# A change to a kernel

A Trainium2 kernel in Tile for eight cores. Each change is traced through the code before it is run; then its result is given, and at the end why.

## The inputs

From the reference program:

~~~python
D_MODEL = 2048
BATCH = 1
SEQ = 256
DEPTH = 1
D_MIX = D_MODEL
D_ATTN = D_MIX // 2
D_SSM = D_MIX - D_ATTN
HEAD_DIM = 128
N_HEADS = D_ATTN // HEAD_DIM
N_KV = 2
HEADS_PER_KV = N_HEADS // N_KV
D_KV = N_KV * HEAD_DIM
CMP_LEN = 32
CMP_STRIDE = 16
CMP_HIDDEN = HEAD_DIM
SEL_BLOCK = 64
N_SELECT = 16
WINDOW = 512
WIN_Q_BLOCK = 128
SEL_Q_BLOCK = 32
N_BUCKETS = 32
MAX_DISTANCE = 128
SSM_GROUP = 16
SSM_GROUPS = D_SSM // SSM_GROUP
SSM_STATE = 64
D_FF = 5632
EPS = 1e-6
N_IN = D_ATTN + 6 * D_KV + 3 * N_HEADS + D_SSM
NEG = -1e30
kernel_name = "hymba_nsa_s5_macaron_block"
~~~

The reference program's inputs, by name, type and shape, before any split over the cores:

~~~text
x: bfloat16 [1, 256, 2048]
ffn1_norm: bfloat16 [1, 2048]
ffn1_w1: bfloat16 [1, 2048, 5632]
ffn1_w3: bfloat16 [1, 2048, 5632]
ffn1_w2: bfloat16 [1, 5632, 2048]
mix_norm: bfloat16 [1, 2048]
w_in: bfloat16 [1, 2048, 3608]
cmp_pe_k: bfloat16 [1, 32, 128]
cmp_w1_k: bfloat16 [1, 4096, 128]
cmp_b1_k: bfloat16 [1, 128]
cmp_w2_k: bfloat16 [1, 128, 128]
cmp_pe_v: bfloat16 [1, 32, 128]
cmp_w1_v: bfloat16 [1, 4096, 128]
cmp_b1_v: bfloat16 [1, 128]
cmp_w2_v: bfloat16 [1, 128, 128]
rel_bias: bfloat16 [32, 8]
ssm_lam_re: bfloat16 [1, 64, 64]
ssm_lam_im: bfloat16 [1, 64, 64]
ssm_log_step: bfloat16 [1, 64]
ssm_b_re: bfloat16 [1, 64, 64, 16]
ssm_b_im: bfloat16 [1, 64, 64, 16]
ssm_c_re: bfloat16 [1, 64, 16, 64]
ssm_c_im: bfloat16 [1, 64, 16, 64]
ssm_d: bfloat16 [1, 1024]
glu_w: bfloat16 [1, 1024, 1024]
glu_b: bfloat16 [1, 1024]
w_out: bfloat16 [1, 2048, 2048]
ffn2_norm: bfloat16 [1, 2048]
ffn2_w1: bfloat16 [1, 2048, 5632]
ffn2_w3: bfloat16 [1, 2048, 5632]
ffn2_w2: bfloat16 [1, 5632, 2048]
final_norm: bfloat16 [2048]
~~~

## The kernel

This version passes the check below. Parts that the changes do not touch are left out, as marked.

~~~python
import math
import ml_dtypes
import numpy as np
import concourse.bass as bass
from concourse import mybir
BF = mybir.dt.bfloat16
HF = mybir.dt.float16
F32 = mybir.dt.float32
ACT = mybir.ActivationFunctionType
ALU = mybir.AluOpType
AX = mybir.AxisListType
MESH = ("core_a", "core_b", "hbm")
NH = 2
T = 256 // NH
EPS = 1e-6
PS = 2.0 ** -6
NEG = -1e30
MAGIC = 12582912.0
GC = math.sqrt(2.0 / math.pi)
L = 8
C = 32
Cn = C // NH
def input_shard_spec():
    col3 = (None, None, MESH)
    return {
        "ffn1_w1": col3, "ffn1_w3": col3, "ffn1_w2": (None, MESH, None),
        "ffn2_w1": col3, "ffn2_w3": col3, "ffn2_w2": (None, MESH, None),
        "mix_norm": (None, MESH), "ffn2_norm": (None, MESH), "final_norm": (MESH,),
        "rel_bias": (None, MESH),
        "ssm_lam_re": (None, MESH, None), "ssm_lam_im": (None, MESH, None),
# ... lines 31 to 35 left out
def _buckets():
    d = np.arange(256)
    nf = np.maximum(d, 1).astype(np.float32)
    large = 16 + (np.log(nf / np.float32(16)) / np.float32(math.log(8.0)) * np.float32(16)).astype(np.int32)
    large = np.minimum(large, 31)
    return np.where(d < 16, d, large)
def _consts():
    idn = np.eye(128, dtype=np.float32)
# ... lines 44 to 54 left out
    b = ml_dtypes.bfloat16
    return idn.astype(b), cst.astype(b), oh.astype(b)
def kernel(tc, ins, outs):
    nc = tc.nc
    V, S, G, PE, Q = nc.vector, nc.scalar, nc.gpsimd, nc.tensor, nc.sync
# ... lines 60 to 63 left out
    oh_d = nc.inline_tensor(oh_np, "oh_tab")
    pid = Q.partition_id()
    pG = pid // 4
    pj = pid % 4
    vG = V.partition_id() // 4
    P = tc.tile_pool
    with P(name="w", bufs=1) as wp, P(name="a", bufs=1) as ap, P(name="tmp", bufs=1) as tp, \
            P(name="psA", bufs=4, space=bass.MemoryType.PSUM) as psA, \
            P(name="psB", bufs=4, space=bass.MemoryType.PSUM) as psB, \
            P(name="dr", bufs=1, space=bass.MemoryType.DRAM) as dp:
        def pa(shape, dt=F32, tag="A"):
            pool = psA if tag == "A" else psB
            return pool.tile(shape, dt, tag=tag, name="ps" + tag)
        hr = range(NH)
        rs = [ap.tile([128, 8, 256], HF, name=f"rs{h}") for h in hr]
        hg = [ap.tile([128, 8, 256], HF, name=f"hg{h}") for h in hr]
        ss1 = [ap.tile([128, 8, 1], F32, name=f"ss1_{h}") for h in hr]
        ss2 = [ap.tile([128, 8, 1], F32, name=f"ss2_{h}") for h in hr]
        ss3 = [ap.tile([128, 8, 1], F32, name=f"ss3_{h}") for h in hr]
        nbs = [(0, 7), (7, 8)]
        kvall = [ap.tile([128, 8, T], HF, name=f"kvall{h}") for h in hr]
        cpall = [ap.tile([128, 8, 2 * nbs[h][1]], F32, name=f"cpall{h}") for h in hr]
        yall = [ap.tile([128, 8, T], BF, name=f"yall{h}") for h in hr]
        aall = [ap.tile([128, 8, T], HF, name=f"aall{h}") for h in hr]
        sall = [ap.tile([128, 8, T], BF, name=f"sall{h}") for h in hr]
        shared = []
        for grp in (rs, hg, ss1, ss2, ss3, kvall, cpall, yall, aall, sall):
            shared += [t[:] for t in grp]
        with tc.collective(replica_groups=[list(range(8))], shared_outs=shared, sems=13 * NH) as cc, \
                tc.manual_schedule():
            semi = [0]
            def send(dst, src, **kw):
                s = cc.sems[semi[0]]
                semi[0] += 1
                inc = cc.remote_dma_broadcast_einops(dst, src, remote_sem=s, **kw)
                cc.wait_inc(s, inc, acquire=[dst])
            def bcast(dst, src):
                f = " ".join("abc"[:len(src.shape) - 1])
                send(dst, src, repeat=f"R p {f} -> S p R {f}")
            def a2a(dst, src):
                send(dst, src, rearrange="R p S f -> S p R f")
            dmas = []
            def ld(o, i, depth=0):
                d = Q.dma_start(out=o, in_=i)
                if depth:
                    tc.add_manual_dep(d.ins, dmas[-depth].ins.name,
                                      mybir.DependencyInfo(mybir.DependencyClass.Sync, mybir.DependencyReason.DATA),
                                      reason="load queue depth")
                dmas.append(d)
            idb = ap.tile([128, 128], BF, name="idb")
            idf = ap.tile([128, 128], F32, name="idf")
            idh = ap.tile([128, 128], HF, name="idh")
            onesf = ap.tile([128, 128], F32, name="onesf")
            onesb = ap.tile([128, 1], BF, name="onesb")
            mhalf = ap.tile([128, 2], F32, name="mhalf")
            cst = ap.tile([128, 297], BF, name="cst")
            jb = cst[:, 0:128]
            xoT = ap.tile([128, 2, 256], F32, name="xoT")
            h1 = ap.tile([128, 2, 256], F32, name="h1")
            R1 = ap.tile([128, 256], F32, name="R1")
            hid1 = ap.tile([128, 6, 256], HF, name="hid1")
            wu = wp.tile([128, 16, 128], BF, name="wu")
            wkv = wp.tile([128, 16, 128], BF, name="wkv")
            wc = wp.tile([128, 16, 67], BF, name="wc")
            wq = wp.tile([128, 16, 128], BF, name="wq")
            ep_ctx = P(name="early", bufs=1)
            ep = ep_ctx.__enter__()
            xr = ep.tile([128, 2, 2048], BF, name="xr")
            g1r = ep.tile([16, 128], BF, name="g1r")
            b1b = ap.tile([128, 2], BF, name="b1b")
            cw2 = ap.tile([128, 2, 128], BF, name="cw2")
            gm = ap.tile([128, 2, 2], BF, name="gm")
            gfb = ap.tile([128, 256], BF, name="gfb")
            lam = ep.tile([128, 2, 4], BF, name="lam")
            lsb = ep.tile([128, 4], BF, name="lsb")
            bcz = ep.tile([128, 2, 4, 2, 16], BF, name="bcz")
            cl = ep.tile([128, 2, 2, 64], BF, name="cl")
            dcol = ap.tile([128, 2], BF, name="dcol")
            rb = ap.tile([33, 1], BF, name="rb")
            ohb = ep.tile([33, 512], BF, name="ohb")
            xo = ep.tile([128, 2, 256], BF, name="xo")
# ... lines 145 to 148 left out
            G.memset(rb[:], NEG)
            xv = ins["x"][0].rearrange("(a p) c -> p a c", p=128)
            def w13_tiles(sfx):
                return (wp.tile([128, 16, 768], BF, name="w13a" + sfx, tag="w13a"),
                        wp.tile([128, 16, 640], BF, name="w13b" + sfx, tag="w13b"))
            def w13_loads(w, n1, n3):
                v1 = ins[n1][0].rearrange("(j p) c -> p j c", p=128)
                v3 = ins[n3][0].rearrange("(j p) c -> p j c", p=128)
                res = [[], []]
                for kc in range(4):
                    ks = slice(kc * 4, kc * 4 + 4)
                    res[0].append([(w[0][:, ks, 0:384], v1[:, ks, 0:384]), (w[0][:, ks, 384:768], v3[:, ks, 0:384])])
                    res[1].append([(w[1][:, ks, 0:320], v1[:, ks, 384:704]), (w[1][:, ks, 384:640], v3[:, ks, 384:640])])
                res[1][0].insert(0, (w[1][:, :, 320:384], v3[:, :, 640:704]))
                return res
            def wsl(w, k, i, b):
                if i < 3:
                    return w[0][:, k, b * 384 + i * 128:b * 384 + i * 128 + 128]
                if i < 5:
                    return w[1][:, k, b * 384 + (i - 3) * 128:b * 384 + (i - 3) * 128 + 128]
                return w[1][:, k, 256:384]
            def w2_tiles(sfx):
                return [wp.tile([128, 2048], BF, name=f"w2_{i}{sfx}", tag=f"w2_{i}") for i in range(6)]
            def w2_load(w2, nm, depth):
                for i in range(6):
                    n = 128 if i < 5 else 64
                    ld(w2[i][0:n, :], ins[nm][0, i * 128:i * 128 + n, :], depth)
            w13 = w13_tiles("x")
            l1 = w13_loads(w13, "ffn1_w1", "ffn1_w3")
            w2 = w2_tiles("x")
            def small(o, i):
                G.dma_start(out=o, in_=i)
            for a, nm in enumerate(("re", "im")):
                small(lam[:, a, :], ins["ssm_lam_" + nm][0].rearrange("(m two) p -> (two p) m", two=2))
            for two in range(2):
                sl = slice(64 * two, 64 * two + 64)
                small(lsb[sl, :], ins["ssm_log_step"][0].rearrange("(m two) -> two m", two=2)[two, :].partition_broadcast(64))
            for two in range(2):
                sl = slice(64 * two, 64 * two + 64)
                for a, nm in enumerate(("re", "im")):
                    small(bcz[sl, a, :, two, :], ins["ssm_b_" + nm][0].rearrange("(m two) p h -> two p m h", two=2)[two])
            small(rb[0:32, :], ins["rel_bias"][:, :])
            small(ohb[:], oh_d[:, :])
            small(dcol[:, 0:1], ins["ssm_d"].rearrange("o f -> f o"))
            small(dcol[:, 1:2], ins["glu_b"].rearrange("o f -> f o"))
            for a, nm in enumerate(("mix_norm", "ffn2_norm")):
                small(gm[:, a, :], ins[nm][0].rearrange("(m p) -> p m", p=128))
            for a, nm in enumerate(("k", "v")):
                small(b1b[:, a:a + 1], ins["cmp_b1_" + nm].rearrange("o f -> f o"))
            ld(idb[:], id_d[:, :])
            ld(g1r[:], ins["ffn1_norm"][0].rearrange("(j p) -> j p", p=128))
            ld(xr[:, :, 0:512], xv[:, :, 0:512])
            ld(xr[:, :, 512:1024], xv[:, :, 512:1024])
            ld(cst[:], cst_d[:, :])
            for kc in range(4):
                for o, i in l1[0][kc]:
                    ld(o, i, 4)
                if kc < 2:
                    ld(xr[:, :, (kc + 2) * 512:(kc + 3) * 512], xv[:, :, (kc + 2) * 512:(kc + 3) * 512], 3)
                if kc == 1:
                    for a, nm in enumerate(("re", "im")):
                        clv = ins["ssm_c_" + nm][0].rearrange("g h p -> (g h) p")
                        ld(cl[:, a, :, :], clv.unsqueeze(1).broadcast_to([128, 2, 64]), 3)
            for kc in range(4):
                for o, i in l1[1][kc]:
                    ld(o, i, 4)
            ld(xo[:], xv[:, :, bass.ds(pid * 256, 256)], 3)
            for a, nm in enumerate(("k", "v")):
                ld(cw2[:, a, :], ins["cmp_w2_" + nm][0], 3)
            ld(gfb[:], ins["final_norm"][:].partition_broadcast(128), 3)
            w2_load(w2, "ffn1_w2", 3)
            win = ins["w_in"][0].rearrange("(j p) c -> p j c", p=128)
            for q_ in range(2):
                ks = slice(8 * q_, 8 * q_ + 8)
                ld(wu[:, ks, :], win[:, ks, bass.ds(2584 + pid * 128, 128)], 3)
            for q_ in range(2):
                ks = slice(8 * q_, 8 * q_ + 8)
                ld(wkv[:, ks, :], win[:, ks, bass.ds(1536 + pj * 256 + pG * 128, 128)], 3)
            ld(wc[:, :, 0:32], win[:, :, bass.ds(1024 + pG * 128 + pj * 32, 32)], 3)
            ld(wc[:, :, 32:64], win[:, :, bass.ds(1280 + pG * 128 + pj * 32, 32)], 3)
            ld(wc[:, :, 64:67], win[:, :, bass.ds(2560 + pid * 3, 3)], 3)
            for q_ in range(2):
                ks = slice(8 * q_, 8 * q_ + 8)
                ld(wq[:, ks, :], win[:, ks, bass.ds(pid * 128, 128)], 3)
            def rstd_from(ssq, n):
                ms = tp.tile([128, n], F32, name="ms", tag="ms", bufs=2)
                V.tensor_scalar(ms[:], ssq, PS * PS / 2048.0, PS * PS * EPS, ALU.mult, ALU.add)
                r = tp.tile([128, n], F32, name="rs", tag="rs", bufs=2)
                G.tensor_tensor(r[:], ms[:], mhalf[:, 0:n], op=ALU.pow)
                return r
            def bcast_rows(r, n, R, c0):
                ps = pa([128, n * 128], F32)
                for i in range(n):
                    dg = tp.tile([128, 128], F32, name="dg", tag="dg", bufs=2)
                    V.tensor_scalar(dg[:], idf[:], r[:, i:i + 1], None, ALU.mult)
                    PE.matmul(ps[:, i * 128:(i + 1) * 128], onesf[:], dg[:], start=True, stop=True)
                S.copy(R[:, c0:c0 + n * 128], ps[:])
            def hid_evict(psg, psu, Rg, Ru, dst, n, w):
                g_ = tp.tile([128, 256], F32, name="g_", tag="g_", bufs=2)
                V.tensor_tensor(g_[0:n, 0:w], psg, Rg, op=ALU.mult)
                th = tp.tile([128, 256], F32, name="th", tag="th", bufs=2)
                S.activation(th[0:n, 0:w], g_[0:n, 0:w], ACT.Tanh, scale=0.5)
                u_ = tp.tile([128, 256], F32, name="u_", tag="u_", bufs=2)
                V.scalar_tensor_tensor(u_[0:n, 0:w], psu, PS, Ru, ALU.mult, ALU.mult)
                V.scalar_tensor_tensor(g_[0:n, 0:w], th[0:n, 0:w], 1.0, g_[0:n, 0:w], ALU.add, ALU.mult)
                V.tensor_tensor(dst, g_[0:n, 0:w], u_[0:n, 0:w], op=ALU.mult)
# ... lines 255 to 258 left out
            g1 = ap.tile([128, 16], F32, name="g1")
            V.tensor_scalar(g1[:], g1ps[:], PS, None, ALU.mult)
            xT = ep.tile([128, 16, 256], HF, name="xT")
            def xtrans(c):
                for kq in (2 * c, 2 * c + 1):
                    ps = pa([128, 2, 256], BF)
                    for k in range(2):
                        for tt in range(2):
                            PE.transpose(ps[:, k, tt * 128:tt * 128 + 128], xr[:, tt, (kq * 2 + k) * 128:(kq * 2 + k + 1) * 128], idb[:])
                    if kq % 2 == 0 or c >= 2:
                        V.tensor_tensor(xT[:, kq * 2:kq * 2 + 2, :], ps[:],
                                        g1[:, kq * 2:kq * 2 + 2].unsqueeze(2).broadcast_to([128, 2, 256]), op=ALU.mult)
                    else:
                        for k in range(2):
                            S.activation(xT[:, kq * 2 + k, :], ps[:, k, :], ACT.Copy, scale=g1[:, kq * 2 + k:kq * 2 + k + 1])
            sq0 = tp.tile([128, 2], F32, name="sq0")
            R0 = R1
            def xstats():
                for tt in range(2):
                    junk = ep.tile([128, 2048], BF, name="junk", tag="jk")
                    S.activation(junk[:], xr[:, tt, :], ACT.Square, accum_out=sq0[:, tt:tt + 1])
                return rstd_from(sq0[:], 2)
            def up1(accs, tiles, ks, korder=True):
                def mm(k, a_, i):
                    for b in range(2 if i < 5 else 1):
                        PE.matmul(a_[:, b * 256:(b + 1) * 256], wsl(w13, k, i, b), xT[:, k, :],
                                  start=(k == 0 and b == 0), stop=(k == 15 and (b == 1 or i == 5)))
                if korder:
                    for k in ks:
                        for a_, i in zip(accs, tiles):
                            mm(k, a_, i)
                else:
                    for a_, i in zip(accs, tiles):
                        for k in ks:
                            mm(k, a_, i)
            def hid1_evict(a_, i):
                if i < 5:
                    hid_evict(a_[:, 0:256], a_[:, 256:512], R0[:], R0[:], hid1[:, i, :], 128, 256)
                else:
                    hid_evict(a_[0:64, 0:256], a_[64:128, 0:256], R0[0:64, :], R0[64:128, :], hid1[0:64, 5, :], 64, 256)
            dcf = ap.tile([128, 2], F32, name="dcf")
            H = ap.tile([128, 384], BF, name="H")
            cmask = ap.tile([128, 15], F32, name="cmask")
            A = ap.tile([128, 2, 9, 4], F32, name="Apow")
            Gn = ap.tile([128, 2, 9, 128], BF, name="Gn")
            ET = ap.tile([128, 2, 8, 128], BF, name="ET")
            Kd = ap.tile([128, 8, 128], BF, name="Kd")
            cosR = ap.tile([128, NH, 4, Cn], F32, name="cosR")
            sO = ap.tile([128, 2, NH, 4, Cn], F32, name="sO")
            rho = ap.tile([128, 2, 4, Cn], F32, name="rho")
            gmf = ap.tile([128, 2, 2], F32, name="gmf")
            def prep():
                def t4(name, n=4):
                    return ep.tile([128, n], F32, name=name)
                lamf = ep.tile([128, 2, 4], F32, name="lamf")
# ... lines 314 to 320 left out
                magn = ep.tile([128, 9, 4], F32, name="magn")
                V.tensor_tensor(magn[:], zz[:].unsqueeze(1).broadcast_to([128, 9, 4]), cst[:, 256:265].unsqueeze(2).broadcast_to([128, 9, 4]), op=ALU.mult)
                S.activation(magn[:], magn[:], ACT.Exp)
                tz, e1, e2 = t4("tz"), t4("e1"), t4("e2")
                S.activation(tz[:], zz[:], ACT.Tanh, scale=0.5)
                mult = cst[:, 256:297].unsqueeze(2).broadcast_to([128, 41, 4])
                vv = ep.tile([128, 41, 4], F32, name="vv")
                V.tensor_tensor(vv[:], thn[:].unsqueeze(1).broadcast_to([128, 41, 4]), mult, op=ALU.mult)
                trig = ep.tile([128, 3, 41, 4], F32, name="trig")
                rnd = ep.tile([128, 41, 4], F32, name="rnd")
                for a, (sc, of) in enumerate(((1.0, 0.0), (1.0, 0.25), (0.5, 0.0))):
                    va = ep.tile([128, 41, 4], F32, name="va", tag="va", bufs=2)
# ... lines 333 to 361 left out
                Bb = ep.tile([128, 2, 4, 32], F32, name="Bb")
                bt = ep.tile([128, 4, 32], F32, name="bt")
                frb = fre[:].unsqueeze(2).broadcast_to([128, 4, 32])
                fib = fim[:].unsqueeze(2).broadcast_to([128, 4, 32])
                for a in range(2):
                    V.tensor_tensor(Bb[:, a], bf_[:, a], frb, op=ALU.mult)
                    V.tensor_tensor(bt[:], bf_[:, 1 - a], fib, op=ALU.mult)
                    V.tensor_tensor(Bb[:, a], Bb[:, a], bt[:], op=(ALU.subtract if a == 0 else ALU.add))
                Bbb = ep.tile([128, 2, 128], BF, name="Bbb")
                V.tensor_copy(Bbb[:], Bb[:].rearrange("p a m x -> p a (m x)"))
                yield
                Cm = ep.tile([128, 2, 4, 32], F32, name="Cm")
                for a in range(2):
                    ps = pa([128, 128], BF)
                    PE.transpose(ps[:], cl[:, a, :, :].rearrange("p t x -> p (t x)"), idb[:])
                    V.tensor_tensor(Cm[:, a].rearrange("p m x -> p (m x)"), ps[:], cst[:, 128:256], op=ALU.mult)
                Cn2 = ep.tile([128, 4, 32], F32, name="Cn2")
                V.tensor_scalar(Cn2[:], Cm[:, 1], -1.0, None, ALU.mult)
                En = ep.tile([128, 2, 8, 128], BF, name="En", tag="jk")
                def cpow(E, dst, n0, n, X, nch, tg, conj=False):
                    for q0 in range(n0, n, nch):
                        q1 = min(n, q0 + nch)
                        shp = [128, q1 - q0, 4, 32]
                        Ar = A[:, 0, q0:q1, :].unsqueeze(3).broadcast_to(shp)
                        Ai = A[:, 1, q0:q1, :].unsqueeze(3).broadcast_to(shp)
                        Xr = X[:, 0].unsqueeze(1).broadcast_to(shp)
                        Xi = X[:, 1].unsqueeze(1).broadcast_to(shp)
                        t1 = ep.tile(shp, F32, name="t1", tag="cp1" + tg)
                        t2 = ep.tile(shp, F32, name="t2", tag="cp2" + tg)
                        d = dst[:, :, q0:q1].rearrange("p a n (m x) -> p a n m x", m=4)
                        E.tensor_tensor(t1[:], Ar, Xr, op=ALU.mult)
                        E.tensor_tensor(t2[:], Ai, Xi, op=ALU.mult)
                        E.tensor_tensor(d[:, 0], t1[:], t2[:], op=ALU.subtract)
                        E.tensor_tensor(t1[:], Ar, Cn2[:].unsqueeze(1).broadcast_to(shp) if conj else Xi, op=ALU.mult)
                        E.tensor_tensor(t2[:], Ai, Xr, op=ALU.mult)
                        E.tensor_tensor(d[:, 1], t1[:], t2[:], op=ALU.subtract if conj else ALU.add)
                cpow(G, Gn, 0, 9, Cm, 3, "b", True)
                yield
                cpow(V, En, 0, 4, Bb, 4, "a")
                yield
                cpow(V, En, 4, 8, Bb, 4, "a")
                yield
                for a in range(2):
                    ps = pa([128, 8, 128], BF)
                    for n in range(8):
                        PE.transpose(ps[:, n, :], En[:, a, n, :], idb[:])
                    S.copy(ET[:, a], ps[:])
                yield
                V.tensor_copy(dcf[:, 0:1], dcol[:, 0:1])
                V.tensor_scalar(dcf[:, 1:2], dcol[:, 1:2], 0.5, None, ALU.mult)
                G.memset(Kd[:], 0.0)
                kps = pa([128, 8, 32], F32, "B")
                for m in range(4):
                    for a in range(2):
                        PE.matmul(kps[32 * m:32 * m + 32, :, :], Bbb[:, a, 32 * m:32 * m + 32],
                                  Gn[:, a, 0:8, 32 * m:32 * m + 32], start=(a == 0), stop=(a == 1), tile_position=(0, 32 * m))
                for m in range(4):
                    V.tensor_copy(Kd[32 * m:32 * m + 32, :, 32 * m:32 * m + 32], kps[32 * m:32 * m + 32, :, :])
                V.scalar_tensor_tensor(Kd[:, 0, :], idf[:], dcf[:, 0:1], Kd[:, 0, :], ALU.mult, ALU.add)
                yield
                for h in hr:
                    jsl = slice(9 + h * Cn, 9 + h * Cn + Cn)
                    V.tensor_copy(cosR[:, h], cosT[:, jsl, :].rearrange("p j m -> p m j"))
                    V.tensor_copy(sO[:, 0, h], sinT[:, jsl, :].rearrange("p j m -> p m j"))
                V.tensor_scalar(sO[:, 1], sO[:, 0], -1.0, None, ALU.mult)
                V.tensor_copy(rho[:], magn[:, 8, :].unsqueeze(1).unsqueeze(3).broadcast_to([128, 2, 4, Cn]))
                V.memset(rho[:, :, :, 0], 0.0)
                yield
            def prep_bias():
                ps = pa([1, 512], F32)
                PE.matmul(ps[:], rb[:], ohb[:], start=True, stop=True)
                wv = ep.tile([1, 512], BF, name="wv")
                S.copy(wv[:], ps[:])
                wvd = dp.tile([1, 512], BF, name="wvd")
                ld(wvd[:], wv[:])
                wva = wvd[:]
                hank = bass.AP(wva.tensor, wva.offset, [[1, 128], [1, 384]])
                ld(H[:], hank)
                yield
                psm = pa([128, 15], F32)
                PE.matmul(psm[:], jb, H[:, 159:384:16], start=True, stop=True)
                V.tensor_scalar(cmask[:], psm[:], -1e29, None, ALU.is_gt)
                yield
                V.tensor_scalar(gmf[:], gm[:], PS, None, ALU.mult)
                for mt in range(2):
                    ps = pa([128, 256], BF)
                    for tt in range(2):
                        PE.transpose(ps[:, tt * 128:tt * 128 + 128], xo[:, tt, mt * 128:mt * 128 + 128], idb[:])
                    S.copy(xoT[:, mt, :], ps[:])
                yield
            def send_norm(h, hres, gidx, ssdst):
                c0 = h * T
                hgs = tp.tile([128, 2, T], HF, name="hgs", tag="hgs", bufs=2)
                V.tensor_tensor(hgs[:], hres[:, :, c0:c0 + T], gmf[:, gidx, :].unsqueeze(2).broadcast_to([128, 2, T]), op=ALU.mult)
                bcast(hg[h][:], hgs[:].rearrange("p m t -> p (m t)"))
                sq = tp.tile([128, 2, T], BF, name="sq", tag="sq", bufs=2)
                S.activation(sq[:], hres[:, :, c0:c0 + T], ACT.Square)
                ps = pa([128, 1], F32, "B")
                for mt in range(2):
                    PE.matmul(ps[:], sq[:, mt, :], onesb[:], start=(mt == 0), stop=(mt == 1))
                sv = tp.tile([128, 1], F32, name="sv", tag="sv", bufs=2)
                V.tensor_copy(sv[:], ps[:])
                bcast(ssdst[:], sv[:])
            def recv_norm(h, ssall, R):
                s = tp.tile([128, 1], F32, name="ssum", tag="ssum", bufs=2)
                V.tensor_reduce(s[:], ssall[:].rearrange("p r f -> p (r f)"), axis=AX.X, op=ALU.add)
                r = rstd_from(s[:], 1)
                bcast_rows(r, 1, R, h * T)
            def evict(i, dst, src):
                if i % 2:
                    V.tensor_copy(dst, src)
                else:
                    S.copy(dst, src)
            def reduce8(h):
                ps = pa([128, 256], F32, "B")
                for r in range(8):
                    PE.matmul(ps[:], idh[:], rs[h][:, r, :], start=(r == 0), stop=(r == 7))
                return ps
            def down1(h):
                sl = slice(h * T, h * T + T)
                accs = [pa([128, 2, 2, T], F32, "B" if h == 0 else "A") for _ in range(4)]
                def mm(b, i, s2, mt):
                    kp = 128 if i < 5 else 64
                    o = (2 * b + s2) * 256 + mt * 128
                    PE.matmul(accs[b][:, s2, mt, :], w2[i][0:kp, o:o + 128], hid1[0:kp, i, sl],
                              start=(i == 0 and s2 == 0 and mt == 0), stop=(i == 5 and s2 == 1 and mt == 1))
                def rows(i, b):
                    for s2 in range(2):
                        for mt in range(2):
                            mm(b, i, s2, mt)
                sd = tp.tile([128, 8, 256], HF, name="sd", tag="sd", bufs=2)
                for i in range(3):
                    for b in range(4):
                        rows(i, b)
                yield
                for b in range(4):
                    rows(3, b)
                yield
                for b in range(4):
                    rows(4, b)
                    rows(5, b)
                    evict(b, sd[:, 2 * b:2 * b + 2, :], accs[b][:].rearrange("p s m t -> p s (m t)"))
                a2a(rs[h][:], sd[:])
                yield
            def finish1(h):
                sl = slice(h * T, h * T + T)
                ps = reduce8(h)
                V.scalar_tensor_tensor(h1[:, :, sl], ps[:].rearrange("p (m t) -> p m t", m=2), 0.25 / PS, xoT[:, :, sl], ALU.mult, ALU.add)
                send_norm(h, h1, 0, ss1[h])
            def run(g, n=1):
                for _ in range(n):
                    next(g)
            pr, pbias = prep(), prep_bias()
            accs0 = [pa([128, 512], F32, "B") for _ in range(3)]
            xtrans(0)
            xtrans(1)
            run(pr)
            up1(accs0, [0, 1, 2], range(0, 4))
            xtrans(2)
            run(pr)
            up1(accs0, [0, 1, 2], range(4, 8))
            xtrans(3)
            r0 = xstats()
            run(pr)
            up1(accs0, [0, 1, 2], range(8, 12))
            run(pr)
            up1(accs0, [0, 1, 2], range(12, 16), False)
            bcast_rows(r0, 2, R0, 0)
            for a_, i in zip(accs0, [0, 1, 2]):
                hid1_evict(a_, i)
            accs1 = [pa([128, 512], F32) for _ in range(3)]
            up1(accs1, [3, 4, 5], range(0, 4))
            run(pr)
            run(pbias, 1)
            up1(accs1, [3, 4, 5], range(4, 10))
            up1(accs1, [3, 4, 5], range(10, 16), False)
            for a_, i in zip(accs1, [3, 4, 5]):
                hid1_evict(a_, i)
            dA, dB = down1(0), down1(1)
            run(dA)
            run(pbias, 2)
            run(dA, 2)
            run(dB, 2)
            finish1(0)
            run(dB, 1)
            run(pr, 3)
            ep_ctx.__exit__(None, None, None)
            lp_ctx = P(name="late", bufs=1)
            lp = lp_ctx.__enter__()
            cw = lp.tile([64, 32, 128], BF, name="cw", tag="cw")
            peT = lp.tile([64, 2, 32], BF, name="peT")
            glw = lp.tile([128, 8, 128], BF, name="glw")
            wo = lp.tile([128, 16, 256], BF, name="wo", tag="wo")
            G.memset(peT[:], 0.0)
            for a, nm in enumerate(("k", "v")):
                ld(cw[32 * a:32 * a + 32, :, :],
                   ins["cmp_w1_" + nm][0].rearrange("(l d) f -> d l f", d=128)[bass.ds(pj * 32, 32), :, :], 3)
                ld(peT[32 * a:32 * a + 32, a, :],
                   ins["cmp_pe_" + nm][0].rearrange("l d -> d l")[bass.ds(pj * 32, 32), :], 3)
            ld(glw[:], ins["glu_w"][0].rearrange("(j p) c -> p j c", p=128), 3)
            wov = ins["w_out"][0].rearrange("(j p) c -> p j c", p=128)
            for q_ in range(2):
                ld(wo[:, 8 * q_:8 * q_ + 8, :], wov[:, 8 * q_:8 * q_ + 8, :], 3)
            w13n = w13_tiles("y")
            l2 = w13_loads(w13n, "ffn2_w1", "ffn2_w3")
            for gi in range(2):
                for kc in range(4):
                    for o, i in l2[gi][kc]:
                        ld(o, i, 3)
            w2n = w2_tiles("y")
            w2_load(w2n, "ffn2_w2", 3)
            ps = pa([128, 2], F32)
            for l in range(32):
                PE.matmul(ps[:], cw[:, l, :], peT[:, :, l], start=(l == 0), stop=(l == 31))
            pec = lp.tile([128, 2], F32, name="pec")
            V.tensor_copy(pec[:], ps[:])
            uT = lp.tile([128, 256], BF, name="uT")
            qT = lp.tile([128, 256], HF, name="qT")
            U4 = lp.tile([128, 4, 256], BF, name="U4")
            G.memset(U4[:], 0.0)
            kcz = lp.tile([64, 2, 256], HF, name="kcz")
            G.memset(kcz[:], 0.0)
            glg = lp.tile([128, 256], F32, name="glg")
            Zs = lp.tile([128, 2, 4], F32, name="Zs")
            Xs = lp.tile([128, 2, 4, 32], BF, name="Xs")
            kvo = lp.tile([128, 4, 256], HF, name="kvo")
            vtok = lp.tile([128, 2, 2, 128], HF, name="vtok")
            kcT = lp.tile([128, 15], HF, name="kcT")
            hcv = lp.tile([128, 2, 15], HF, name="hcv")
            h2 = lp.tile([128, 2, 256], F32, name="h2")
            R2 = R1
            def gelu2(src, dst, n, w):
                q_ = tp.tile([128, T], F32, name="gq", tag="gq", bufs=2)[:, 0:w]
                S.activation(q_[0:n, :], src, ACT.Square)
                V.tensor_scalar(q_[0:n, :], q_[0:n, :], GC * 0.044715, GC, ALU.mult, ALU.add)
                V.tensor_tensor(q_[0:n, :], q_[0:n, :], src, op=ALU.mult)
                S.activation(q_[0:n, :], q_[0:n, :], ACT.Tanh)
                V.scalar_tensor_tensor(dst, q_[0:n, :], 1.0, src, ALU.add, ALU.mult)
            def proj(h, w, M):
                ps = pa([128, T], F32)
                for k in range(16):
                    PE.matmul(ps[0:M, :], w[:, k, 0:M], hg[h][:, k // 2, (k % 2) * 128:(k % 2) * 128 + 128], start=(k == 0), stop=(k == 15))
                return ps
            def mixer(h):
                c0 = h * T
                sl = slice(c0, c0 + T)
                j0 = h * Cn
                recv_norm(h, ss1[h], R1)
                pu = proj(h, wu, 128)
                V.tensor_tensor(uT[:, sl], pu[:], R1[:, sl], op=ALU.mult)
                for m in range(4):
                    msl = slice(32 * m, 32 * m + 32)
                    if m < 2:
                        V.tensor_copy(U4[msl, m, sl], uT[msl, sl])
                    else:
                        S.copy(U4[msl, m, sl], uT[msl, sl])
                yield
                pc = proj(h, wc, 67)
                V.tensor_tensor(kcz[0:32, 0, sl], pc[0:32, :], R1[0:32, sl], op=ALU.mult)
                V.tensor_tensor(kcz[32:64, 1, sl], pc[32:64, :], R1[32:64, sl], op=ALU.mult)
                V.tensor_tensor(glg[64:67, sl], pc[64:67, :], R1[64:67, sl], op=ALU.mult)
                yield
                pk = proj(h, wkv, 128)
                kvs = lp.tile([128, T], HF, name="kvs", tag="kvs", bufs=2)
# ... lines 626 to 631 left out
                for a in range(2):
                    for i in range(L):
                        for m in range(4):
                            PE.matmul(sps[:, a, m, :], ET[:, a, L - 1 - i, :], U4[:, m, sl].rearrange("p (j i) -> p j i", i=L)[:, :, i],
                                      start=first, stop=(a == 1 and m == 3 and i == L - 1))
                            first = False
                tA = tp.tile([128, 2, 4 * Cn], F32, name="tA", tag="tA", bufs=2)
                tB = tp.tile([128, 2, 4 * Cn], F32, name="tB", tag="tB", bufs=2)
                sv_ = sps[:].rearrange("p a m j -> p a (m j)")
                cb = cosR[:, h].rearrange("p m j -> p (m j)").unsqueeze(1).broadcast_to([128, 2, 4 * Cn])
                s0 = sO[:, 0, h].rearrange("p m j -> p (m j)").unsqueeze(1).broadcast_to([128, 2, 4 * Cn])
                V.tensor_tensor(tA[:], sv_, cb, op=ALU.mult)
                V.tensor_tensor(tB[:], sv_, s0, op=ALU.mult)
# ... lines 645 to 647 left out
                if h > 0:
                    tC = tp.tile([128, 2, 4], F32, name="tC", tag="tC")
                    V.tensor_tensor(tC[:], Zs[:], rho[:, :, :, 1], op=ALU.mult)
                    V.tensor_tensor(t4_[:, :, :, 0], t4_[:, :, :, 0], tC[:], op=ALU.add)
                zt = tp.tile([128, 2, 4 * Cn], F32, name="zt", tag="zt", bufs=2)
# ... lines 653 to 665 left out
                for l in range(32):
                    q0 = 16 * n0 + l
                    PE.matmul(cps[:], cw[:, l, :], kcz[:, :, q0:q0 + 16 * (nb - 1) + 1:16], start=(l == 0), stop=(l == 31))
                cpv = tp.tile([128, 2, nb], F32, name="cpv", tag="cpv", bufs=2)
                V.tensor_tensor(cpv[:], cps[:], pec[:].unsqueeze(2).broadcast_to([128, 2, nb]), op=ALU.add)
                bcast(cpall[h][:], cpv[:].rearrange("p a n -> p (a n)"))
                yield
# ... lines 673 to 676 left out
                for d in range(L):
                    PE.matmul(yps[:, :, d:L], Kd[:, d, :], uv[:, :, 0:L - d], start=(d == 0), stop=False)
                js = max(j0, 1)
                for i in range(L):
# ... lines 681 to 685 left out
                ys = tp.tile([128, T], BF, name="ys", tag="ys", bufs=2)
                gelu2(yps[:].rearrange("p j i -> p (j i)"), ys[:], 128, T)
                bcast(yall[h][:], ys[:])
                yield
                V.tensor_copy(kvo[:, :, sl], kvall[h][:, bass.ds(vG * 4, 4), :])
                psv = pa([128, 2, 128], HF, "B")
                for b in range(2):
                    PE.transpose(psv[:, b, :], kvo[:, 2 * b + 1, sl], idh[:])
# ... lines 694 to 696 left out
                gt = tp.tile([128, 3], F32, name="gt", tag="gt", bufs=2)
# ... lines 698 to 701 left out
                hb_ = H[:, 128 - 128 * h:128 - 128 * h + ns]
                PE.matmul(sp2[:, :, 0:ns], jb, hb_.unsqueeze(1).broadcast_to([128, 2, ns]), start=True, stop=False)
                for b in range(2):
                    PE.matmul(sp2[:, b, 0:ns], qT[:, sl], kvo[:, 2 * b, 0:ns], start=False, stop=(b == 1))
                mx = tp.tile([128, 2], F32, name="mx", tag="mx", bufs=2)
                V.tensor_reduce(mx[:], sp2[:, :, 0:ns], axis=AX.X, op=ALU.max, negate=True)
                sm = tp.tile([128, 2], F32, name="sm", tag="sm", bufs=2)
                pb = lp.tile([128, 2, 256], HF, name="pb", tag="pb", bufs=2)
# ... lines 710 to 714 left out
                dgs = lp.tile([128, 2, 128], HF, name="dgs", tag="dgs", bufs=2)
# ... lines 716 to 723 left out
                pT = lp.tile([128, 2, 2, 128], HF, name="pT", tag="pT", bufs=2)
                S.copy(pT[:, :, 0:h + 1, :], pst[:, :, 0:h + 1, :])
                yield
                hs_ = tp.tile([128, 2, nb], F32, name="chs", tag="chs", bufs=2)
                hsum = tp.tile([128, 2 * nb], F32, name="hsum", tag="hsum", bufs=2)
                V.tensor_reduce(hsum[:], cpall[h][:, bass.ds(vG * 4, 4), :].rearrange("p r f -> p f r"), axis=AX.X, op=ALU.add)
                V.tensor_tensor(hs_[:], hsum[:].rearrange("p (a n) -> p a n", a=2), b1b[:].unsqueeze(2).broadcast_to([128, 2, nb]), op=ALU.add)
                hgl = tp.tile([128, 2 * nb], F32, name="hgl", tag="hgl", bufs=2)
                gelu2(hs_[:].rearrange("p a n -> p (a n)"), hgl[:], 128, 2 * nb)
                V.tensor_scalar(hcv[:, :, n0:n0 + nb], hgl[:].rearrange("p (a n) -> p a n", a=2), 0.5, None, ALU.mult)
                yield
                psk = pa([128, nb], F32)
                PE.matmul(psk[:], cw2[:, 0, :], hcv[:, 0, n0:n0 + nb], start=True, stop=True)
                V.tensor_copy(kcT[:, n0:n0 + nb], psk[:])
                psv2 = pa([15, 128], F32)
                PE.matmul(psv2[0:nn, :], hcv[:, 1, 0:nn], cw2[:, 1, :], start=True, stop=True)
                vcb = lp.tile([15, 128], HF, name="vcb", tag="vcb", bufs=2)
                V.tensor_copy(vcb[0:nn, :], psv2[0:nn, :])
# ... lines 742 to 746 left out
                mxc = tp.tile([128, 1], F32, name="mxc", tag="mxc", bufs=2)
                V.tensor_reduce(mxc[:], psc[:, 0:nn], axis=AX.X, op=ALU.max, negate=True)
                smc = tp.tile([128, 1], F32, name="smc", tag="smc", bufs=2)
                sc_ = tp.tile([128, 15], F32, name="sc_", tag="sc_", bufs=2)
                pcb = tp.tile([128, 15], HF, name="pcb", tag="pcb", bufs=2)
# ... lines 752 to 765 left out
                zt2 = tp.tile([128, T], F32, name="zt2", tag="zt2", bufs=2)
                S.activation(zt2[:], zps[:], ACT.Tanh, bias=dcf[:, 1:2], scale=0.25)
                V.scalar_tensor_tensor(zt2[:], zt2[:], 1.0, ys[:], ALU.add, ALU.mult)
                ssb = lp.tile([128, T], BF, name="ssb", tag="ssb", bufs=2)
                V.tensor_scalar(ssb[:], zt2[:], 0.25, None, ALU.mult)
                bcast(sall[h][:], ssb[:])
                yield
                pstc = pa([15, 128], HF, "B")
                PE.transpose(pstc[0:nn, :], pcb[:, 0:nn], idh[:])
                pcT = tp.tile([15, 128], HF, name="pcT", tag="pcT", bufs=2)
# ... lines 776 to 784 left out
                asb = lp.tile([128, T], HF, name="asb", tag="asb", bufs=2)
# ... lines 786 to 798 left out
            h2t = lp.tile([128, 2, 256], F32, name="h2t")
            def ffn2(h):
# ... lines 801 to 818 left out
                sd = tp.tile([128, 8, 256], HF, name="sd", tag="sd", bufs=2)
                accs = [pa([128, 512], F32, "B") for _ in range(4)]
                def mm(q, i):
                    kp = 128 if i < 5 else 64
                    PE.matmul(accs[q][:], hid1[0:kp, i, sl], w2n[i][0:kp, q * 512:(q + 1) * 512], start=(i == 0), stop=(i == 5))
# ... lines 824 to 833 left out
            def finish2(h):
                ps = reduce8(h)
                V.scalar_tensor_tensor(h2t[:, h, :], ps[:], 0.25 / PS, h2t[:, h, :], ALU.mult, ALU.add)
                sv = tp.tile([128, 1], F32, name="sv3", tag="sv", bufs=2)
                jk = tp.tile([128, 256], F32, name="jk", tag="jk2", bufs=2)
                fs = lp.tile([128, 256], HF, name="fs", tag="fs", bufs=2)
                V.scalar_tensor_tensor(fs[:], h2t[:, h, :], PS, gfb[:], ALU.mult, ALU.mult)
                bcast(fdst[h][:], fs[:])
                S.activation(jk[:], h2t[:, h, :], ACT.Square, accum_out=sv[:])
                bcast(ss3[h][:], sv[:])
                yield
                s = tp.tile([128, 1], F32, name="ssum", tag="ssum", bufs=2)
                V.tensor_reduce(s[:], ss3[h][:].rearrange("p r f -> p (r f)"), axis=AX.X, op=ALU.add)
                r = rstd_from(s[:], 1)
                osb = lp.tile([128, 8, 256], BF, name="osb", tag="cw" if h else "wo")
# ... lines 849 to 856 left out
            order = ("A1 A2 fB A3 A4 A5 A6 B1 A7 A8 B2 B3 A9 A10 B4 A11 A12 B5 A13 A14 B6 A15 B7 A16 B8 B9 B10 B11 "
                     "U0 B12 B13 U1 B14 B15 U2 B16 U3 U4 U5 V0 UD V1 V2 FA V3 V4 FA V5 VD FB FB")
            gens = {"A": mA, "B": mB, "U": ffn2(0), "V": ffn2(1), "FA": finish2(0), "FB": finish2(1)}
            for st in order.split():
                if st == "fB":
                    finish1(1)
                else:
                    run(gens[st] if st in gens else gens[st[0]])
            lp_ctx.__exit__(None, None, None)
~~~

## The check

Each version is built for the chip and then run in the instruction-level simulator with its race detector on. The run must end, and the outputs must be finite and agree with the reference within bounds. A version can fail by a data race, a semaphore race, a deadlock, NaN or inf, wrong values, a read of memory that it has not written, or a refusal by the build. The simulator fills memory that was never written with NaN and refuses most reads of bytes that still belong to an earlier tile. Tile gives a tile its slot at its first write; tiles of one tag take their slots in the order in which the code first writes them, while other ready work may be reordered; a deadlock over slots is found when the kernel is built.

## Change 1, to the kernel above

~~~diff
--- before.py
+++ after.py
@@ -105,6 +105,8 @@
             dmas = []
             def ld(o, i, depth=0):
                 d = Q.dma_start(out=o, in_=i)
+                if depth < 0:
+                    return
                 if depth:
                     tc.add_manual_dep(d.ins, dmas[-depth].ins.name,
                                       mybir.DependencyInfo(mybir.DependencyClass.Sync, mybir.DependencyReason.DATA),
@@ -208,14 +210,14 @@
                 if kc == 1:
                     for a, nm in enumerate(("re", "im")):
                         clv = ins["ssm_c_" + nm][0].rearrange("g h p -> (g h) p")
-                        ld(cl[:, a, :, :], clv.unsqueeze(1).broadcast_to([128, 2, 64]), 3)
+                        ld(cl[:, a, :, :], clv.unsqueeze(1).broadcast_to([128, 2, 64]), -1)
             for kc in range(4):
                 for o, i in l1[1][kc]:
                     ld(o, i, 4)
-            ld(xo[:], xv[:, :, bass.ds(pid * 256, 256)], 3)
+            ld(xo[:], xv[:, :, bass.ds(pid * 256, 256)], -1)
             for a, nm in enumerate(("k", "v")):
-                ld(cw2[:, a, :], ins["cmp_w2_" + nm][0], 3)
-            ld(gfb[:], ins["final_norm"][:].partition_broadcast(128), 3)
+                ld(cw2[:, a, :], ins["cmp_w2_" + nm][0], -1)
+            ld(gfb[:], ins["final_norm"][:].partition_broadcast(128), -1)
             w2_load(w2, "ffn1_w2", 3)
             win = ins["w_in"][0].rearrange("(j p) c -> p j c", p=128)
             for q_ in range(2):
@@ -395,6 +397,7 @@
                         E.tensor_tensor(t1[:], Ar, Cn2[:].unsqueeze(1).broadcast_to(shp) if conj else Xi, op=ALU.mult)
                         E.tensor_tensor(t2[:], Ai, Xr, op=ALU.mult)
                         E.tensor_tensor(d[:, 1], t1[:], t2[:], op=ALU.subtract if conj else ALU.add)
+                G.memset(Kd[:], 0.0)
                 cpow(G, Gn, 0, 9, Cm, 3, "b", True)
                 yield
                 cpow(V, En, 0, 4, Bb, 4, "a")
@@ -409,8 +412,7 @@
                 yield
                 V.tensor_copy(dcf[:, 0:1], dcol[:, 0:1])
                 V.tensor_scalar(dcf[:, 1:2], dcol[:, 1:2], 0.5, None, ALU.mult)
-                G.memset(Kd[:], 0.0)
-                kps = pa([128, 8, 32], F32, "B")
+                kps = pa([128, 8, 32], F32)
                 for m in range(4):
                     for a in range(2):
                         PE.matmul(kps[32 * m:32 * m + 32, :, :], Bbb[:, a, 32 * m:32 * m + 32],
@@ -433,10 +435,10 @@
                 wv = ep.tile([1, 512], BF, name="wv")
                 S.copy(wv[:], ps[:])
                 wvd = dp.tile([1, 512], BF, name="wvd")
-                ld(wvd[:], wv[:])
+                G.dma_start(out=wvd[:], in_=wv[:])
                 wva = wvd[:]
                 hank = bass.AP(wva.tensor, wva.offset, [[1, 128], [1, 384]])
-                ld(H[:], hank)
+                G.dma_start(out=H[:], in_=hank)
                 yield
                 psm = pa([128, 15], F32)
                 PE.matmul(psm[:], jb, H[:, 159:384:16], start=True, stop=True)
@@ -522,6 +524,7 @@
             up1(accs0, [0, 1, 2], range(4, 8))
             xtrans(3)
             r0 = xstats()
+            run(pbias)
             run(pr)
             up1(accs0, [0, 1, 2], range(8, 12))
             run(pr)
@@ -532,19 +535,15 @@
             accs1 = [pa([128, 512], F32) for _ in range(3)]
             up1(accs1, [3, 4, 5], range(0, 4))
             run(pr)
-            run(pbias, 1)
             up1(accs1, [3, 4, 5], range(4, 10))
             up1(accs1, [3, 4, 5], range(10, 16), False)
             for a_, i in zip(accs1, [3, 4, 5]):
                 hid1_evict(a_, i)
             dA, dB = down1(0), down1(1)
+            run(pr)
             run(dA)
             run(pbias, 2)
-            run(dA, 2)
-            run(dB, 2)
-            finish1(0)
-            run(dB, 1)
-            run(pr, 3)
+            run(pr, 2)
             ep_ctx.__exit__(None, None, None)
             lp_ctx = P(name="late", bufs=1)
             lp = lp_ctx.__enter__()
@@ -552,6 +551,10 @@
             peT = lp.tile([64, 2, 32], BF, name="peT")
             glw = lp.tile([128, 8, 128], BF, name="glw")
             wo = lp.tile([128, 16, 256], BF, name="wo", tag="wo")
+            U4 = lp.tile([128, 4, 256], BF, name="U4")
+            G.memset(U4[:], 0.0)
+            kcz = lp.tile([64, 2, 256], HF, name="kcz")
+            G.memset(kcz[:], 0.0)
             G.memset(peT[:], 0.0)
             for a, nm in enumerate(("k", "v")):
                 ld(cw[32 * a:32 * a + 32, :, :],
@@ -570,6 +573,10 @@
                         ld(o, i, 3)
             w2n = w2_tiles("y")
             w2_load(w2n, "ffn2_w2", 3)
+            run(dA, 2)
+            run(dB, 2)
+            finish1(0)
+            run(dB, 1)
             ps = pa([128, 2], F32)
             for l in range(32):
                 PE.matmul(ps[:], cw[:, l, :], peT[:, :, l], start=(l == 0), stop=(l == 31))
@@ -577,10 +584,6 @@
             V.tensor_copy(pec[:], ps[:])
             uT = lp.tile([128, 256], BF, name="uT")
             qT = lp.tile([128, 256], HF, name="qT")
-            U4 = lp.tile([128, 4, 256], BF, name="U4")
-            G.memset(U4[:], 0.0)
-            kcz = lp.tile([64, 2, 256], HF, name="kcz")
-            G.memset(kcz[:], 0.0)
             glg = lp.tile([128, 256], F32, name="glg")
             Zs = lp.tile([128, 2, 4], F32, name="Zs")
             Xs = lp.tile([128, 2, 4, 32], BF, name="Xs")
~~~

### Trace

1. Hunks in order.
   - `ld`: a negative depth returns after the DMA, with no manual dependency and no append to `dmas`.
   - The loads of `cl`, `xo`, `cw2` and `gfb` get depth -1.
   - `G.memset(Kd[:], 0.0)` moves before the `cpow` of `Gn`.
   - `kps` moves from PSUM tag B to tag A.
   - The DRAM bounce of `wvd` and `H` moves from Q to G.
   - The first `pbias` step moves to just after `xstats()`.
   - One `run(pr)` goes before `run(dA)`, `run(pr, 2)` after `pbias`. The rest of `dA`, `dB` and `finish1(0)` moves below `w2_load(w2n, "ffn2_w2", 3)`.
   - `U4`, `kcz` and their memsets move to the top of `late`.

2. `ld`. Does any index `dmas[-depth]` run out? The first entries are `idb`, `g1r`, two `xr` pieces and `cst`: five. The first depth-4 load takes `g1r`. The later depths 3 and 4 always find older entries. Every manual edge points from a later to an earlier Q load, so it makes no cycle. The edges say only "load queue depth". The real readers (transposes of `cl` and `xo`, matmuls on `cw2`, the multiply by `gfb`) name the tiles themselves, and Tile places the waits from the accesses. Closed.

3. Generator counts. `pr` before the change: 1+1+1+1+1 and then 3, which is 8. After: the same five, then 1, then 2, again 8. Printed yields are seven (after `Bbb`, `Gn`, two `En` halves, `ET`, `Kd`, `rho`). One more must lie in the left-out part of `prep`, since the passing code advances eight times. So trip 3 is `Cm` and `Gn`, trips 4 and 5 `En`, trip 6 `ET`, trip 7 `Kd`, trip 8 `cosR` and `rho`. `pbias` goes 1 then 2, before and after. `dA` is 1+2 and `dB` 2+1, three yields each. Nothing is left unrun and nothing raises StopIteration.

4. `Kd`. The memset is traced in trip 3, the four diagonal copies and the `scalar_tensor_tensor` in trip 7. `Kd` lives in `ap` under its own name, so no other tile shares the slot. V's writes overlap the G memset and get a wait on it. Off-diagonal zeros are written before `yps` reads `Kd`. Closed by the tile's access history.

5. `kps` in A. At trip 7 `run(dA)` has first-written all four B accumulators (rows `i` 0 to 2 for `b` 0 to 3), and these are evicted only in `dA`'s third step. A fifth B tile there would wait on work traced later, so the new tag matters. A holds four slots: `accs1` used three and is read out in `hid1_evict`; the `ET` pair, `psm`, two `xo` transposes and `kps` follow, each with an eviction next to it. `[128, 8, 32]` fp32 is 1024 bytes, inside one 2 KiB bank. The four `m` groups write partitions 32m to 32m+31, and the Trainium skill's PSUM page makes start flags independent between quadrants. `dB`'s four A accumulators come after. Closed.

6. The bounce through DRAM. `S.copy(wv[:], ps[:])` writes 512 bf16; G writes `wvd`, then G reads it through `hank`. The last element is 127+383 = 510, inside 512. The skill's DMA page warns that one queue does not order two DMAs, so a semaphore is needed between them. The same tensor handle `wva.tensor` with `wva.offset` is used, so Tile sees a write and a read of one DRAM tile and emits that wait. Both transfers keep bf16 and neither touches PSUM, so GpSimd may issue them.
   Could G block itself? Earlier on G are the `rb` and `ohb` loads and the `pow`; `wv` needs PE on `rb` and `ohb`, which were issued before. The A slot for `ps` comes after `xtrans(3)`, whose tiles are evicted by V. No cycle.
   `rb` row 32 still comes from `G.memset(rb[:], NEG)`. `H` is read in the next `pbias` step, after the write.

7. Closing `early` sooner. Which `ep` tiles are touched after the exit? `dA`, `dB` and `finish1(0)` read `w2` (`wp`), `hid1`, `xoT`, `gmf`, `onesb`, `idh` (`ap`) and `tp` tiles. `xoT` and `gmf` are written in `run(pbias, 2)`, before the exit. `cosT`, `sinT` and `magn` are last read in trip 8, also before it. Nothing of `ep` is read later.

8. `U4` and `kcz`. Allocation and full memset now precede the loads; the mixer writes sub-blocks later under the same names. In `late` they take the same bytes per partition (2048 and 1024), only earlier. The memsets wait for the `early` bytes to be released, by work already traced. Zeros outside the diagonal of `U4` are written before `sps` reads them. Closed.

9. `w2n`. `w2_tiles("y")` reuses tags `w2_0` to `w2_5` with one slot each. The load into `w2n[0]` is now traced when `dA` has done only rows 0 to 2, and `dB` none. Does the load overwrite weights still needed, or deadlock? `mm` reads `w2[i][0:kp, o:o + 128]` from the old tile objects. Tile's release of a tile depends on all its accessors, those traced later included, so the new tile obtains its slot only after `dB`'s last `rows(i, b)` on that tile. An overwrite is thus excluded.

10. Cycle test for step 9. `w2n[5]` waits for `dB`'s `rows(5, 3)`. On PE that lies behind the `reduce8(0)` matmuls, which need `rs[0]` from `dA`'s a2a.
    - `dA`'s `rows(3..5)` need old `w2`, `hid1` and B accumulators already held: all present.
    - `sd` has two buffers, so `dA` and `dB` each get one.
    - `dB` takes the four A slots, free by step 5. `finish1(0)` takes B slots freed by `dA`'s evictions.
    - The `w13n` loads ahead on Q wait for `up1`, finished earlier; `cw`, `glw` and `wo` wait for `early`.

11. What remains of the cycle is the a2a. If its issue were on Q, bound behind the blocked load of `w2n[4]` or `w2n[5]`, then `reduce8(0)` would wait for ever. The printed code shows only `cc.remote_dma_broadcast_einops`, without the issuing engine. So printed lines do not establish a cycle; they leave a possible one, given `tc.manual_schedule()`.

12. `pec` needs `cw` and `peT`, loaded before `w2n` on Q; its A slot comes once `dB` has evicted. `ffn2` reads `w2n` after its loads (its body is partly left out).

13. Weighing: steps 2 to 8 close on a dependency or a count. The riskiest new access is the early load into `w2n` over live `w2`; the slot release after all accessors of the old tile, as in `mm`, protects the data. The residual danger is a hang if sends share Q in fixed order. The forecast is a pass.

Verdict before the run: it passes the check (chance of passing: 69 in 100).

### Result

The version passed the check.

## Why change 1 passed

A near version deadlocked:

~~~text
concourse.bass_interp.DeadlockException: Deadlock detected!
Tile psB_774 (needed by I-775, InstMatmult from kernel.py::418) is waiting for a slot of tag 'B' of pool 'psB' (bufs=4); all of that tag's slots are held by psB_707, psB_708, psB_709, psB_710.
If the tiles on a line above must be live at the same time, raise bufs= for their tag or give some of them another tag.
Core 0, ins I-776, InstMatmult from kernel.py::418 deadlocked waiting for instruction I-775, InstMatmult from kernel.py::418 to start in instruction I-776
Core 0, ins I-777, InstMatmult from kernel.py::418 deadlocked waiting for instruction I-776, InstMatmult from kernel.py::418 to start in instruction I-777
[cut]
~~~

From that version to this one:

~~~diff
--- before.py
+++ after.py
@@ -413,5 +413,5 @@
                 V.tensor_copy(dcf[:, 0:1], dcol[:, 0:1])
                 V.tensor_scalar(dcf[:, 1:2], dcol[:, 1:2], 0.5, None, ALU.mult)
-                kps = pa([128, 8, 32], F32, "B")
+                kps = pa([128, 8, 32], F32)
                 for m in range(4):
                     for a in range(2):
~~~

The place most likely to break is the tag of `kps`. The change puts `run(pr, 2)` between the steps of `down1(0)`. `run(dA)` opens four accumulators with tag "B" (`accs = [pa([128, 2, 2, T], F32, "B" if h == 0 else "A") ...]`) and stops after `i` 0 to 2. `run(pr, 2)` then builds `Kd`, and only further down does `run(dA, 2)` evict the four. Pool `psB` has `bufs=4`.

The near version still had `kps = pa([128, 8, 32], F32, "B")`, a fifth live B tile. Its message says so: psB_774, needed by I-775, waits for tag 'B', whose slots are all held by psB_707 to psB_710. These are very likely the four accumulators. Their evictions need matmuls traced after those into `kps`, and `tc.manual_schedule()` keeps PE in that order, so no slot ever comes free.

With `kps = pa([128, 8, 32], F32)` the tile takes a slot of tag "A". There `accs1`, the `ET` pair, `psm` and the two `xo` tiles are all read out by lines traced earlier, and `dB` claims its four A slots only later.

In the earlier passing kernel `run(pr, 3)` came after `run(dA, 2)`, which protected the B tag. The deciding rule, that a tag with all slots held makes a new tile wait, and for ever if under `tc.manual_schedule()` the holders' evictions need matmuls traced after those into the new tile, comes from the message, from `bufs=4` and from the code.

On a chip. No chip run of this version is shown, and a pass in the simulator leaves that open.

The trace in hindsight. The forecast was right. Step 5 decided it: four B accumulators held, "a fifth B tile there would wait on work traced later", and A slots already read out. That is the near version's message. 

Step 11 left open whether the a2a could sit behind a blocked `w2n` load; the pass shows that no such deadlock arises in the simulator, while the issuing engine stays unprinted. Step 3's eighth yield rests on left-out lines of `prep`, as does step 7's claim about `early` tiles in part; the pass agrees with both. Step 12 leaned on the partly left-out `ffn2`.

To carry over. Under `tc.manual_schedule()`, when a generator that holds PSUM accumulators is suspended and other work is run in between, count the live tiles of each tag at that point against `bufs`, and, where they fill it, check that a holder's eviction is traced before the newcomer's first write.
